# A change to a kernel

A Trainium2 kernel in raw Bass. Each change is traced through the code before it is run; then its result is given, and at the end why.

## The inputs

From the reference program:

~~~python
D_MODEL = 1024
BATCH = 1
SEQ = 256
DEPTH = 2
PLE_DIM = 256
EPS = 1e-6
N_ATTN_HEADS = 8
N_BUCKETS = 32
MAX_DISTANCE = 128
SC_WIDTH = D_MODEL // 2
CONV_WIDTH = 3
SWA_HEADS = N_ATTN_HEADS
SWA_KV_HEADS = 2
SWA_HEAD_DIM = (D_MODEL // 2) // SWA_HEADS
SWA_WINDOW = 128
SWA_BLOCK = 128
SWA_Q_WIDTH = SWA_HEADS * SWA_HEAD_DIM
SWA_KV_WIDTH = SWA_KV_HEADS * SWA_HEAD_DIM
D_IN_EVEN = 3 * SC_WIDTH + SWA_Q_WIDTH + 2 * SWA_KV_WIDTH
MOBA_HEADS = N_ATTN_HEADS
MOBA_HEAD_DIM = D_MODEL // MOBA_HEADS
MOBA_BLOCK = 256
MOBA_TOPK = 3
MOBA_Q_CHUNK = 32
D_FF = ((8 * D_MODEL // 3 + 127) // 128) * 128
N_EXPERTS = 8
TOP_K = 2
D_FF_EXPERT = 7 * D_MODEL // 2
N_EVEN = (DEPTH + 1) // 2
N_ODD = DEPTH // 2
kernel_name = "hybrid_conv_swa_moba_moe_trunk"
_drawn_inputs = setup_inputs
def setup_inputs(seed: int = 0) -> dict:
    key = jax.random.key(seed)
    ks = iter(jax.random.split(key, 40))
    f32 = jnp.float32
    def dense(shape, fan_in):
        return jax.random.normal(next(ks), shape, f32) * (fan_in ** -0.5)
    def gain(shape):
        return 1.0 + 0.05 * jax.random.normal(next(ks), shape, f32)
    return {
        "x": jax.random.normal(next(ks), (BATCH, SEQ, D_MODEL), f32),
        "p": jax.random.normal(next(ks), (DEPTH, BATCH, SEQ, PLE_DIM), f32),
        "rel_bias": 0.5 * jax.random.normal(next(ks), (N_BUCKETS, N_ATTN_HEADS), f32),
        "final_norm": gain((D_MODEL,)),
        "e_norm_mix": gain((N_EVEN, D_MODEL)),
        "e_w_in": dense((N_EVEN, D_MODEL, D_IN_EVEN), D_MODEL),
        "e_conv_w": dense((N_EVEN, CONV_WIDTH, SC_WIDTH), CONV_WIDTH),
        "e_sinks": 0.5 * jax.random.normal(next(ks), (N_EVEN, SWA_HEADS), f32),
        "e_w_out": dense((N_EVEN, SC_WIDTH + SWA_Q_WIDTH, D_MODEL), SC_WIDTH + SWA_Q_WIDTH),
        "e_norm_ffn": gain((N_EVEN, D_MODEL)),
        "e_ffn_gate": dense((N_EVEN, D_MODEL, D_FF), D_MODEL),
        "e_ffn_up": dense((N_EVEN, D_MODEL, D_FF), D_MODEL),
        "e_ffn_down": dense((N_EVEN, D_FF, D_MODEL), D_FF),
        "e_norm_ple": gain((N_EVEN, D_MODEL)),
        "e_ple_gate": dense((N_EVEN, D_MODEL, D_MODEL), D_MODEL),
        "e_ple_proj": dense((N_EVEN, PLE_DIM, D_MODEL), PLE_DIM),
        "o_norm_mix": gain((N_ODD, D_MODEL)),
        "o_w_qkv": dense((N_ODD, D_MODEL, 3 * D_MODEL), D_MODEL),
        "o_w_o": dense((N_ODD, D_MODEL, D_MODEL), D_MODEL),
        "o_norm_ffn": gain((N_ODD, D_MODEL)),
        "o_router": dense((N_ODD, D_MODEL, N_EXPERTS), D_MODEL),
        "o_exp_gate": dense((N_ODD, N_EXPERTS, D_MODEL, D_FF_EXPERT), D_MODEL),
        "o_exp_up": dense((N_ODD, N_EXPERTS, D_MODEL, D_FF_EXPERT), D_MODEL),
        "o_exp_down": dense((N_ODD, N_EXPERTS, D_FF_EXPERT, D_MODEL), D_FF_EXPERT),
        "o_norm_ple": gain((N_ODD, D_MODEL)),
        "o_ple_gate": dense((N_ODD, D_MODEL, D_MODEL), D_MODEL),
        "o_ple_proj": dense((N_ODD, PLE_DIM, D_MODEL), PLE_DIM),
    }
def setup_inputs(seed=0):
    import zlib
    import numpy as np
    out = dict(_drawn_inputs(seed))
    spreads = {}
    factors = {'e_sinks': 4.742, 'o_norm_ple': 66.872, 'e_norm_ple': 3.262, 'o_norm_mix': 2.96}
    for name, (base, spread) in spreads.items():
        noise = np.random.default_rng([zlib.crc32(name.encode()), seed]).standard_normal(out[name].shape)
        drawn = base * np.exp(spread * noise) if base else spread * noise
        out[name] = jnp.asarray(drawn.astype(out[name].dtype))
    for name, factor in factors.items():
        out[name] = (out[name] * factor).astype(out[name].dtype)
    return out
~~~

## The kernel

This version passes the check below. Parts that the changes do not touch are left out, as marked.

~~~python
from contextlib import ExitStack
import numpy as np
import concourse.bass as bass
from concourse import mybir
# ... lines 5 to 10 stand in the diff
P = 128
SEQ, D, HEADS, BUCKETS, PLE = 256, 1024, 8, 32, 256
TT = SEQ // P
KC = D // P
EPS = 1e-6
HALF = 512
MASKED = -1e30
DIAGS = 3 * P
SC = D // 2
SWA_D, SWA_KV, SWA_WINDOW = 64, 2, 128
MOBA_D = D // HEADS
D_FF = 2816
PAIRS = D_FF // (2 * P)
EXPERTS, TOP_K, D_FFE = 8, 2, 3584
BLOCKS = D_FFE // HALF
EXTRA = 3
JOBS = EXPERTS + EXTRA
# ... lines 28 to 37 left out
JOB_TILES = 6 * BLOCKS
# ... lines 39 to 42 left out
C_EIDX = C_BEFORE + EXPERTS * EXPERTS
C_END = C_EIDX + EXPERTS
# ... lines 45 to 64 left out
def trunk(nc, x, p, rel_bias, final_norm, e_norm_mix, e_w_in, e_conv_w, e_sinks, e_w_out,
          e_norm_ffn, e_ffn_gate, e_ffn_up, e_ffn_down, e_norm_ple, e_ple_gate, e_ple_proj,
          o_norm_mix, o_w_qkv, o_w_o, o_norm_ffn, o_router, o_exp_gate, o_exp_up, o_exp_down,
          o_norm_ple, o_ple_gate, o_ple_proj, consts, onehots, out):
# ... lines 69 to 74 stand in the diff
        def sem(name):
            return ctx.enter_context(nc.semaphore(name))
        raw = sb("raw", [P, RAW, TILE])
        w_hi = sb("w_hi", [P, SPLIT, TILE], F32R)
        w_lo = sb("w_lo", [P, SPLIT, TILE], F32R)
        h = sb("h", [P, TT, D])
        xn = sb("xn", [P, TT, D])
        x_hi = sb("x_hi", [P, KC, SEQ], F32R)
        x_lo = sb("x_lo", [P, KC, SEQ], F32R)
        m_hi = sb("m_hi", [P, KC, SEQ], F32R)
        m_lo = sb("m_lo", [P, KC, SEQ], F32R)
# ... lines 86 to 90 left out
        zeros_r = sb("zeros_r", [P, P], F32R)
# ... lines 92 to 103 left out
        work = sb("work", [P, 6 * D])
# ... lines 105 to 107 left out
        p_raw = work[:, 5 * D:6 * D].rearrange("p (l t n) -> p l t n", l=2, t=TT)
        q0T = work[:, 0:D].rearrange("p (j t) -> p j t", j=4)
        k0T = work[:, D:D + SEQ]
        v0 = work[:, D + SEQ:D + 2 * SEQ].rearrange("p (t n) -> p t n", t=TT)
        c_sb = work[:, 1536:2048].rearrange("p (j t) -> p j t", j=2)
        cu = work[:, 2048:2048 + 4 * (SEQ + 2)].rearrange("p (j t) -> p j t", j=4)
        conv_y = work[:, 3200:3712].rearrange("p (j t) -> p j t", j=2)
        conv_a = work[:, 3712:4224].rearrange("p (j t) -> p j t", j=2)
        q1T = work[:, 0:2 * D].rearrange("p (j t) -> p j t", j=HEADS)
        k1T = work[:, 2 * D:4 * D].rearrange("p (j t) -> p j t", j=HEADS)
        v1 = work[:, 4 * D:6 * D].rearrange("p (t n) -> p t n", t=TT)
# ... lines 119 to 124 stand in the diff
        place = work[:, 3 * D + 4 * P:3 * D + 6 * P]
        route = work[:, 4 * D:5 * D]
        logitT = work[0:EXPERTS, 5 * D:5 * D + SEQ]
        hid_hi = [m_hi[:, 2 * i:2 * i + 2] for i in range(2)]
        hid_lo = [m_lo[:, 2 * i:2 * i + 2] for i in range(2)]
        hidT_hi = m_hi[:, 0:2].rearrange("p a (b s) -> p (a b) s", b=2)
        hidT_lo = m_lo[:, 0:2].rearrange("p a (b s) -> p (a b) s", b=2)
# ... lines 132 to 137 stand in the diff
        bank = [ctx.enter_context(nc.psum_tensor(f"bank{i}", [P, HALF], F32)) for i in range(8)]
        tile_loaded = [sem(f"tile_loaded{i}") for i in range(RAW)]
        hi_made, lo_made, tile_used = sem("hi_made"), sem("lo_made"), sem("tile_used")
        x_loaded, cst_loaded = [sem("x_loaded0"), sem("x_loaded1")], sem("cst_loaded")
        diag_in_loaded, aux_loaded = sem("diag_in_loaded"), sem("aux_loaded")
        first_gain_loaded = sem("first_gain_loaded")
        gain_loaded = [sem("gain_loaded0"), sem("gain_loaded1")]
        diag_ready, diag_copied = sem("diag_ready"), sem("diag_copied")
        diag_stored = [sem("diag_stored0"), sem("diag_stored1")]
        bias_loaded = [sem("bias_loaded0"), sem("bias_loaded1")]
        taps_ready, taps_made = sem("taps_ready"), sem("taps_made")
        pT_ready, p_hi_made, p_lo_made = sem("pT_ready"), sem("p_hi_made"), sem("p_lo_made")
        r_hi_made, r_lo_made = sem("r_hi_made"), sem("r_lo_made")
        memsets_done = sem("memsets_done")
        h_ready, squares_made, xn_ready = sem("h_ready"), sem("squares_made"), sem("xn_ready")
        xT_ready, x_hi_made, x_lo_made = sem("xT_ready"), sem("x_hi_made"), sem("x_lo_made")
        vec_step = sem("vec_step")
        q0_made, kv0_made, c_made, b_made = sem("q0_made"), sem("kv0_made"), sem("c_made"), sem("b_made")
        conv_hi_made, conv_lo_made, conv_made = sem("conv_hi_made"), sem("conv_lo_made"), sem("conv_made")
        qkv1_made = sem("qkv1_made")
        scores_ready, negmax_ready, exp_made = sem("scores_ready"), sem("negmax_ready"), sem("exp_made")
        probs_ready, probT_ready, probT_made = sem("probs_ready"), sem("probT_ready"), sem("probT_made")
        oT_ready, oT_hi_made, oT_lo_made = sem("oT_ready"), sem("oT_hi_made"), sem("oT_lo_made")
        silu_made, hid_made = sem("silu_made"), sem("hid_made")
        hid_hi_made, hid_lo_made = sem("hid_hi_made"), sem("hid_lo_made")
        gated_made = sem("gated_made")
        sig_made, proj_made = sem("sig_made"), sem("proj_made")
        logitT_ready, logitT_made = sem("logitT_ready"), sem("logitT_made")
        logits_ready, route_exp_ready, route_exp_made = sem("logits_ready"), sem("route_exp_ready"), sem("route_exp_made")
        chosen_ready, ranks_ready, jobs_ready = sem("chosen_ready"), sem("ranks_ready"), sem("jobs_ready")
        pick_made, gather_ready, xg_hi_made, xg_lo_made = sem("pick_made"), sem("gather_ready"), sem("xg_hi_made"), sem("xg_lo_made")
        job_read = sem("job_read")
        pickT_ready, place_made = sem("pickT_ready"), sem("place_made")
# ... lines 171 to 177 stand in the diff
        def last_job(eng):
            eng.wait_ge(jobs_ready, 1)
            return eng.value_load(job_int[0:1, 3:4], min_val=EXPERTS - 1, max_val=JOBS - 1)
        def each_job(eng, body):
            with eng.Fori(0, EXPERTS - 1) as j:
                body(j)
            last = last_job(eng)
            with eng.If(last > EXPERTS - 1):
                with eng.Fori(EXPERTS - 1, last) as j:
                    body(j)
            body(last, last=True)
            return last + 1
# ... lines 190 to 210 left out
        def _(sp):
# ... lines 212 to 270 left out
            nj = last_job(sp) + 1
# ... lines 272 to 276 left out
            for q in range(4):
                t, cols = q // 2, slice(q % 2 * HALF, (q % 2 + 1) * HALF)
                sp.wait_ge(xn_ready, 4 * 6 + q + 1)
                sp.dma_start(out[0, t * P:(t + 1) * P, cols], xn[:, t, cols]).then_inc(out_stored, 16)
            sp.wait_ge(out_stored, 16 * 4)
        @block.gpsimd
        def _(pool):
# ... lines 284 to 289 left out
            pool.dma_start(sink[:, :], bass.AP(tensor=e_sinks.tensor, offset=0, ap=[[0, P], [1, HEADS]])).then_inc(aux_loaded, 16)
# ... lines 291 to 295 left out
            def store_diagonals(layer):
                pool.dma_start(diag_dram[layer], diag[:, layer * DIAGS:(layer + 1) * DIAGS].unsqueeze(1)
                               .broadcast_to((HEADS, P, DIAGS))).then_inc(diag_stored[layer], 16)
            def load_bias(layer):
                pool.wait_ge(diag_stored[layer], 16)
                for first, col, n in ((P, 0, P), (0, P, 2 * P)):
                    pool.dma_start(bias[:, :, col:col + n],
                                   bass.AP(tensor=diag_dram.tensor, offset=layer * HEADS * P * DIAGS + P - 1 + first,
                                           ap=[[DIAGS - 1, P], [P * DIAGS, HEADS], [1, n]])).then_inc(bias_loaded[layer], 16)
            pool.wait_ge(diag_copied, 2)
            store_diagonals(0)
            load_bias(0)
# ... lines 308 to 316 stand in the diff
               .then_inc(first_gain_loaded, 16)
            act.dma_start(cst[:, :], consts).then_inc(cst_loaded, 16)
            def split(n, slot=None, rounds=None):
                slot = n % RAW if slot is None else slot
                rounds = n // RAW if rounds is None else rounds
                act.wait_ge(tile_loaded[slot], 16 * rounds + 16)
                act.activation(w_hi[:, slot % SPLIT], raw[:, slot], ACT.Copy).then_inc(hi_made, 1)
# ... lines 324 to 328 left out
            def norm(i, between):
                for t in range(TT):
                    for half in range(2):
                        act.wait_ge(*((h_ready, 4 * (i - 1) + 2 * t + half + 1) if i else (x_loaded[t], 16)))
                        at = slice(half * HALF, (half + 1) * HALF)
# ... lines 334 to 338 left out
                for g, half, t, b in norm_groups(i):
                    act.wait_ge(xT_ready, 4 * i + g + 1)
                    act.activation(x_hi[:, 4 * half:4 * half + 4, t * P:(t + 1) * P],
                                   b[:, :].rearrange("p (c t) -> p c t", c=4), ACT.Copy).then_inc(x_hi_made, 1)
            def attention(layer, lead, extra):
# ... lines 344 to 353 left out
                def output(hd):
                    act.wait_ge(oT_ready, first + hd + 1)
                    dst, src = head_out(layer, hd, m_hi)
                    act.activation(dst, src, ACT.Copy).then_inc(oT_hi_made, 1)
# ... lines 358 to 360 left out
                for hd in range(HEADS):
# ... lines 362 to 367 left out
                    act.activation(probT[:, hd % 2], bank[6][:, 0:DIAGS], ACT.Copy).then_inc(probT_made, 1)
# ... lines 369 to 371 left out
            def split_q(n):
                act.wait_ge(tile_loaded[n], 16)
                for dst, src in zip(by_group(w_hi[:, n], True), by_group(raw[:, n], False)):
                    ins = act.activation(dst, src, ACT.Copy)
                ins.then_inc(hi_made, 1)
# ... lines 377 to 379 left out
            for l in range(2):
                act.wait_ge(diag_ready, l + 1)
                act.activation(diag[:, l * DIAGS:(l + 1) * DIAGS], bank[2 + l][0:HEADS, 0:DIAGS], ACT.Copy).then_inc(diag_copied, 1)
            step(Q0_T)
            act.wait_ge(tile_used, Q0_T + 2)
            for j in range(4):
                act.activation(q0T[:, j], bank[j][:, 0:SEQ], ACT.Copy).then_inc(q0_made, 1)
            split(Q0_T + 1 + SPLIT)
            act.wait_ge(tile_used, KV_T + 1)
            act.activation(k0T, bank[4][:, 0:SEQ], ACT.Copy).then_inc(kv0_made, 1)
            act.activation(v0, bank[5][:, 0:SEQ].rearrange("p (t n) -> p t n", t=TT), ACT.Copy).then_inc(kv0_made, 1)
            split(KV_T + SPLIT)
            act.wait_ge(taps_ready, 1)
            act.activation(conv_w[:, :], bank[1][:, 0:12], ACT.Copy).then_inc(taps_made, 1)
            for l in range(2):
                act.wait_ge(pT_ready, l + 1)
                act.activation(p_hi[:, l], bank[6 + l][:, :].rearrange("p (c t) -> p c t", c=2), ACT.Copy).then_inc(p_hi_made, 1)
            act.activation(r_hi[:, :, :], r_raw[:, :, :], ACT.Copy).then_inc(r_hi_made, 1)
# ... lines 398 to 402 left out
            def conv_tile(n):
                act.wait_ge(tile_used, CONV_T + n + 1)
                i, part = n // 3, n % 3
                if part == 0:
                    if i:
                        act.wait_ge(conv_made, 1)
                    act.activation(c_sb, bank[(3 * i) % 4][:, :].rearrange("p (j t) -> p j t", j=2), ACT.Copy).then_inc(c_made, 1)
                if part == 2:
                    act.wait_ge(conv_made, i + 1)
                    act.activation(m_hi[:, 2 * i:2 * i + 2], conv_a, ACT.Copy).then_inc(conv_hi_made, 1)
# ... lines 413 to 418 left out
            def ffn_up(n, i, parity, slot, rounds):
# ... lines 420 to 424 left out
                act.activation(hid_hi[parity], hid.rearrange("p (j t) -> p j t", j=2), ACT.Copy).then_inc(hid_hi_made, 1)
# ... lines 426 to 429 left out
            with act.Fori(0, (PAIRS - 1) // 2) as r:
# ... lines 431 to 433 left out
                    step(n + 2 + 6 * r, (n + 2) % RAW, rounds(n + 2) + r)
            def sigmoids(done, n):
                for b in range(4):
                    wait_sum(act, done, b, n)
                    act.activation(sig[:, b], bank[4 + b][:, :], ACT.Sigmoid).then_inc(sig_made, 1)
            norm(2, lambda: step(PLE0_T - 1))
            for i in range(3):
                step(PLE0_T + i)
            load_table(1, ACT.Sigmoid)
            sigmoids(2, PLE0_T + 4)
            norm(3, lambda: step(PLE0_T + 3))
            load_table(2, ACT.Exp)
# ... lines 446 to 451 stand in the diff
                else:
                    dst, src = v1[:, :, pair * 2 * P:(pair + 1) * 2 * P], bank[i % 4][:, :].rearrange("p (t n) -> p t n", t=TT)
                act.activation(dst, src, ACT.Copy).then_inc(qkv1_made, 1)
# ... lines 455 to 466 left out
            act.activation(logitT, bank[0][0:EXPERTS, 0:SEQ], ACT.Copy).then_inc(logitT_made, 1)
# ... lines 468 to 473 left out
            for b in range(4):
                act.activation(proj1[:, b], bank[b][:, :], ACT.Copy).then_inc(proj_made, 1)
            def gathered(j):
                for half in range(2):
                    act.wait_ge(gather_ready, 2 * j + (half + 1))
                    act.activation(x_hi[:, 4 * half:4 * half + 4, 0:P],
                                   bank[4 + half][:, :].rearrange("p (c t) -> p c t", c=4), ACT.Copy).then_inc(xg_hi_made, 1)
            def expert(j, last=False):
# ... lines 482 to 489 left out
                def silu_of():
                    act.activation(silu, bank[0][:, :], ACT.Silu).then_inc(e_silu_made, 1)
                def hidT_of(b):
                    act.wait_ge(hidT_ready, BLOCKS * j + b + 1)
                    act.activation(hidT_hi, bank[2][:, :].rearrange("p (c t) -> p c t", c=4), ACT.Copy).then_inc(hidT_hi_made, 1)
                st(0)
# ... lines 496 to 503 stand in the diff
                    silu_of()
                    hidT_of(b - 1)
                    for k in range(3):
                        st(k, b)
                hidT_of(BLOCKS - 1)
                st(JOB_TILES - 3)
# ... lines 510 to 520 stand in the diff
            load_table(4, ACT.Sigmoid)
            n = GATE1_T + JOB_TILES * nj
            norm(5, lambda: step(n - 1, (GATE1_T - 1) % RAW, (GATE1_T - 1 + SPLIT) // RAW + (JOB_TILES // RAW) * nj))
            step(n, GATE1_T % RAW, (GATE1_T + SPLIT) // RAW + (JOB_TILES // RAW) * nj)
# ... lines 525 to 527 left out
        @block.tensor
        def _(pe):
            def three(dst, stat_hl, mov_hl, start, stop, tick=None):
                for i, (a, b) in enumerate(PASSES):
                    mm = pe.matmul(dst, stat_hl[a], mov_hl[b], start=start and i == 0, stop=stop and i == 2)
                if tick is not None:
                    mm.then_inc(tick, 1)
# ... lines 535 to 572 left out
            def norm(i):
                for g, half, t, b in norm_groups(i):
                    pe.wait_ge(xn_ready, 4 * i + g + 1)
                    for c in range(4):
                        at = (4 * half + c) * P
                        mm = pe.transpose(b[:, c * P:(c + 1) * P], xn[:, t, at:at + P], ident)
                    mm.then_inc(xT_ready, 1)
            def attention(layer, qT_of, kT_of, v_of, lead, extra, out_tile):
# ... lines 581 to 605 left out
                for hd in range(HEADS):
# ... lines 607 to 611 left out
                    for c in range(3):
                        mm = pe.transpose(bank[6][:, c * P:(c + 1) * P], score[:, a % 2, c * P:(c + 1) * P], ident)
# ... lines 614 to 665 left out
            for l in range(2):
                for c in range(2):
                    for t in range(TT):
                        mm = pe.transpose(bank[6 + l][:, c * SEQ + t * P:c * SEQ + (t + 1) * P],
# ... lines 670 to 681 left out
            for b in range(4, 8):
                for q in range(4):
                    pe.matmul(bank[b][:, q * P:(q + 1) * P], zeros_r[:, :], zeros_r[:, :], start=q == 0, stop=False,
                              skip_group_check=True)
            def acc_down(n, a, slot, last):
                wait_tile(n)
                w = w_tile(slot, D)
                for b in range(4):
                    t, half = b // 2, b % 2
                    for kk in range(2):
                        for i, (s, m) in enumerate(PASSES):
                            mm = pe.matmul(bank[4 + b][:, :], a[s][:, kk, t * P:(t + 1) * P],
                                           w[m][:, kk, half * HALF:(half + 1) * HALF], start=False,
                                           stop=last and (kk, i) == (1, 2), skip_group_check=True)
                    if b == 3:
                        mm.then_inc(tile_used, 1)
                    elif last:
                        mm.then_inc(sum_ready, 1)
# ... lines 700 to 710 left out
            def gate(i, n, at):
# ... lines 712 to 748 left out
            for t in range(TT):
                mm = pe.transpose(bank[4][:, t * EXPERTS:(t + 1) * EXPERTS], logitT[:, t * P:(t + 1) * P],
                                  cst[0:EXPERTS, C_IDENT:C_IDENT + EXPERTS])
            mm.then_inc(logits_ready, 1)
# ... lines 753 to 755 left out
            tri, ones = cst[:, C_TRI:C_TRI + P], cst[:, C_ONES:C_ONES + P]
            chosen = [route[:, 64 + 8 * t:72 + 8 * t] for t in range(TT)]
            pe.matmul(bank[5][:, 0:8], tri, chosen[0], start=True, stop=True)
            pe.matmul(bank[5][:, 8:16], tri, chosen[1], start=True, stop=False)
# ... lines 760 to 776 stand in the diff
            def expert(j, last=False):
                def up(k, b=None):
                    for i in range(4):
                        if b is not None and i == 2:
                            turn(b - 1)
                        n = MOE_T + k + i
                        wait_tile(n + JOB_TILES * j if b is None else n + JOB_TILES * j + 6 * b)
                        if b is None and i < 2:
                            pe.wait_ge(xg_lo_made, 2 * j + (i + 1))
                        w = w_tile(n, HALF)
# ... lines 787 to 793 stand in the diff
                        wait_tile(n + JOB_TILES * j if b is None else n + JOB_TILES * j + 6 * b)
                        w = w_tile(n, D)
                        for half in range(2):
# ... lines 797 to 803 stand in the diff
                            elif stop and i:
                                mm.then_inc(y_ready, 1)
                def turn(b):
                    pe.wait_ge(e_hid_made, BLOCKS * j + b + 1)
                    for c in range(4):
# ... lines 809 to 837 stand in the diff
            steps = [0]
            def link(ins):
                ins.then_inc(vec_step, 1)
                steps[0] += 1
                ve.wait_ge(vec_step, steps[0])
            def split(n, slot=None):
                slot = n % RAW if slot is None else slot % RAW
                ve.wait_ge(hi_made, n + 1)
                ve.tensor_tensor(w_lo[:, slot % SPLIT], raw[:, slot], w_hi[:, slot % SPLIT], ALU.subtract).then_inc(lo_made, 1)
            def norm(i, between=None):
# ... lines 848 to 856 left out
                for half, t in QUARTERS if i < 6 else [(half, t) for t in range(TT) for half in range(2)]:
                    at = slice(half * HALF, (half + 1) * HALF)
                    ve.scalar_tensor_tensor(out=xn[:, t, at], in0=h[:, t, at], scalar=rstd[:, t:t + 1], in1=gain[:, i % 2, at],
                                            op0=ALU.mult, op1=ALU.mult).then_inc(xn_ready, 1)
# ... lines 861 to 864 left out
                for g, half, t, b in norm_groups(i):
                    ve.wait_ge(x_hi_made, 4 * i + g + 1)
                    at = (slice(None), slice(4 * half, 4 * half + 4), slice(t * P, (t + 1) * P))
                    ve.tensor_tensor(x_lo[at], b[:, :].rearrange("p (c t) -> p c t", c=4), x_hi[at],
                                     ALU.subtract).then_inc(x_lo_made, 1)
            def add_banks(first, done, n):
                for t in range(TT):
                    for half in range(2):
                        wait_sum(ve, done, 2 * t + half, n)
                        at = h[:, t, half * HALF:(half + 1) * HALF]
                        ve.tensor_tensor(at, at, bank[first + 2 * t + half][:, :], ALU.add).then_inc(h_ready, 1)
            def attention(layer, scale, lead, extra):
                first = layer * HEADS
                def maxima(hd):
# ... lines 879 to 890 left out
                    else:
                        ve.tensor_scalar(st[:, 1, :], st[:, 0, :], -1.0, None, ALU.mult).then_inc(negmax_ready, 1)
                def output(hd):
                    ve.wait_ge(oT_hi_made, first + hd + 1)
                    dst, src = head_out(layer, hd, m_lo)
                    ve.tensor_tensor(dst, src, head_out(layer, hd, m_hi)[0], ALU.subtract).then_inc(oT_lo_made, 1)
# ... lines 897 to 899 left out
                for hd in range(HEADS):
# ... lines 901 to 907 left out
                    ve.tensor_scalar(s[:, P:DIAGS], s[:, P:DIAGS], st[:, 4, 1:2], None, ALU.mult).then_inc(probs_ready, 1)
# ... lines 909 to 914 left out
            ve.memset(zeros_r[:, :].bitcast(F32), 0.0).then_inc(memsets_done, 1)
# ... lines 916 to 918 left out
            def split_q(n):
                ve.wait_ge(hi_made, n + 1)
                for dst, src, hi in zip(by_group(w_lo[:, n], True), by_group(raw[:, n], False), by_group(w_hi[:, n], True)):
                    ins = ve.tensor_tensor(dst, src, hi, ALU.subtract)
# ... lines 923 to 942 left out
            def conv_tile(n):
# ... lines 944 to 946 left out
                if part == 1:
                    ve.wait_ge(c_made, i + 1)
                    link(ve.tensor_tensor(cu[:, 2 * i:2 * i + 2, 2:SEQ + 2], c_sb, ps, ALU.mult))
                    for tap in range(3):
                        for j in range(2):
                            src, w = cu[:, 2 * i + j, tap:tap + SEQ], conv_w[:, 4 * tap + 2 * i + j:4 * tap + 2 * i + j + 1]
                            if tap == 0:
                                ins = ve.tensor_scalar(conv_y[:, j], src, w, None, ALU.mult)
                            else:
                                ins = ve.scalar_tensor_tensor(out=conv_y[:, j], in0=src, scalar=w, in1=conv_y[:, j],
# ... lines 957 to 976 left out
            def hidden_lo(i, parity):
                ve.wait_ge(hid_hi_made, i + 1)
                ve.tensor_tensor(hid_lo[parity], hid.rearrange("p (j t) -> p j t", j=2), hid_hi[parity],
                                 ALU.subtract).then_inc(hid_lo_made, 1)
# ... lines 981 to 994 left out
            def embed(l, proj):
                for t in range(TT):
                    for half in range(2):
                        b = 2 * t + half
                        ve.wait_ge(sig_made, 4 * l + b + 1)
                        ve.tensor_tensor(sig[:, b], sig[:, b], proj(b), ALU.mult).then_inc(gated_made, 1)
                        ve.wait_ge(gated_made, 4 * l + b + 1)
                        at = h[:, t, half * HALF:(half + 1) * HALF]
                        ve.tensor_tensor(at, at, sig[:, b], ALU.add).then_inc(h_ready, 1)
# ... lines 1004 to 1021 left out
            E = EXPERTS
            R = lambda a, n: route[:, a:a + n]
# ... lines 1024 to 1026 left out
            rank = R(48, 16).rearrange("p (t e) -> p t e", t=TT)
            chosen = R(64, 16).rearrange("p (t e) -> p t e", t=TT)
            gate = R(80, 16).rearrange("p (t e) -> p t e", t=TT)
            pos1 = R(96, 16).rearrange("p (t e) -> p t e", t=TT)
            den, rden = R(112, 2), R(114, 2)
            over, orank, eid = R(116, 8), R(124, 8), R(144, 4)
# ... lines 1033 to 1039 left out
            eidx = cst[:, C_EIDX:C_END]
# ... lines 1041 to 1043 left out
            ve.tensor_scalar(negtop, top, -1.0, None, ALU.mult).then_inc(route_exp_ready, 1)
            for t in range(TT):
                mine = logit[:, t].unsqueeze(2).broadcast_to((P, E, E))
# ... lines 1047 to 1052 left out
            ve.tensor_scalar(chosen, rank, TOP_K - 0.5, None, ALU.is_lt).then_inc(chosen_ready, 1)
            ve.wait_ge(chosen_ready, 1)
            ve.wait_ge(route_exp_made, 2)
            link(ve.tensor_tensor(ex, ex, chosen, ALU.mult))
            link(ve.tensor_reduce(den, ex, AX, ALU.add))
            link(ve.reciprocal(rden, den))
            for t in range(TT):
                link(ve.tensor_scalar(gate[:, t], ex[:, t], rden[:, t:t + 1], None, ALU.mult))
            ve.wait_ge(ranks_ready, 1)
            ve.tensor_scalar(over, bank[5][:, 2 * E:3 * E], P + 0.5, None, ALU.is_gt)
            link(ve.scalar_tensor_tensor(out=pos1, in0=bank[5][:, 0:2 * E].rearrange("p (t e) -> p t e", t=TT),
                                         scalar=1.0, in1=chosen, op0=ALU.add, op1=ALU.mult))
# ... lines 1065 to 1077 stand in the diff
                    ve.wait_ge(xg_hi_made, 2 * j + (half + 1))
# ... lines 1079 to 1089 stand in the diff
                    split(n + JOB_TILES * j if b is None else n + JOB_TILES * j + 6 * b, n)
                def hidden_of(k, b, looped):
                    n = MOE_T + k + 1 + JOB_TILES * j
                    ve.wait_ge(tile_used, n + 6 * b if looped else n)
                    ve.wait_ge(e_silu_made, BLOCKS * j + b + 1)
                    ve.tensor_tensor(hid, silu, bank[1][:, :], ALU.mult).then_inc(e_hid_made, 1)
                def hidT_of(b):
                    ve.wait_ge(hidT_hi_made, BLOCKS * j + b + 1)
                    ve.tensor_tensor(hidT_lo, bank[2][:, :].rearrange("p (c t) -> p c t", c=4), hidT_hi,
                                     ALU.subtract).then_inc(hidT_lo_made, 1)
# ... lines 1100 to 1110 stand in the diff
                    lo(0, b)
# ... lines 1112 to 1117 stand in the diff
                    gathered(j + 1)
# ... lines 1119 to 1129 stand in the diff
            ve.tensor_reduce(orank, tmp, AX, ALU.add)
            link(ve.tensor_reduce(eid[:, 3:4], over, AX, ALU.add))
            for o in range(EXTRA):
                ins = ve.scalar_tensor_tensor(out=is_o[:, o], in0=orank, scalar=float(o), in1=over, op0=ALU.is_equal, op1=ALU.mult)
            link(ins)
            link(ve.tensor_scalar(eid[:, 3:4], eid[:, 3:4], float(EXPERTS - 1), None, ALU.add))
            link(ve.tensor_tensor(eid_terms, is_o, eidx.unsqueeze(1).broadcast_to((P, EXTRA, E)), ALU.mult))
            for q, of in enumerate((pos1, gate)):
                for t in range(TT):
                    ins = ve.tensor_tensor(terms[:, q, t], is_o, of[:, t].unsqueeze(1).broadcast_to((P, EXTRA, E)), ALU.mult)
            link(ins)
            ve.tensor_reduce(eid[:, 0:EXTRA], eid_terms, AX, ALU.add)
            link(ve.tensor_reduce(sums, terms, AX, ALU.add))
            ve.tensor_scalar(jobs[:, E:JOBS, 0].rearrange("p o t -> p t o"), sums[:, 0], -1.0 - P, None, ALU.add)
# ... lines 1144 to 1151 stand in the diff
            embed(1, lambda b: proj1[:, b])
            norm(6)
_INS = ["x", "p", "rel_bias", "final_norm", "e_norm_mix", "e_w_in", "e_conv_w", "e_sinks", "e_w_out",
        "e_norm_ffn", "e_ffn_gate", "e_ffn_up", "e_ffn_down", "e_norm_ple", "e_ple_gate", "e_ple_proj",
# ... lines 1156 to 1169 left out
~~~

## The check

Each version is built for the chip and then run in the instruction-level simulator with its race detector on. The run must end, and the outputs must be finite and agree with the reference within bounds. A version can fail by a data race, a semaphore race, a deadlock, NaN or inf, wrong values, a read of memory that it has not written, or a refusal by the build. The simulator fills memory that was never written with NaN and refuses most reads of bytes that still belong to an earlier tile.

## Change 1, to the kernel above

~~~diff
--- before.py
+++ after.py
@@ -5,6 +5,7 @@
 F32 = mybir.dt.float32
 F32R = mybir.dt.float32r
 I32 = mybir.dt.int32
+U32 = mybir.dt.uint32
 ALU = mybir.AluOpType
 ACT = mybir.ActivationFunctionType
 AX = mybir.AxisListType.X
@@ -69,6 +70,8 @@
     gains = [e_norm_mix[0:1], e_norm_ffn[0:1], e_norm_ple[0:1], o_norm_mix[0:1], o_norm_ffn[0:1],
              o_norm_ple[0:1], final_norm.rearrange("(a d) -> a d", a=1)]
     diag_dram = nc.dram_tensor("diag_scratch", (2, HEADS, P, DIAGS), F32, kind="Internal").ap()
+    xg_dram = nc.dram_tensor("xg_scratch", (JOBS * P, D), F32, kind="Internal").ap()
+    y_dram = nc.dram_tensor("y_scratch", (JOBS * P, D), F32, kind="Internal").ap()
     with ExitStack() as ctx:
         def sb(name, shape, dt=F32):
             return ctx.enter_context(nc.sbuf_tensor(name, shape, dt))
@@ -119,6 +122,9 @@
         silu = work[:, 0:HALF]
         hid = work[:, HALF:2 * HALF]
         sig = work[:, 2 * D:4 * D].rearrange("p (b n) -> p b n", b=4)
+        xg_sb = work[:, D:2 * D]
+        zero_rows = work[:, 4 * D:5 * D]
+        y_of = [[xn[:, 0], xn[:, 1]], [work[:, D:2 * D], work[:, 5 * D:6 * D]]]
         y_sb = work[:, 2 * D:3 * D]
         pick = work[:, 3 * D:3 * D + 2 * P].rearrange("p (t s) -> p t s", t=TT)
         pick_g = work[:, 3 * D + 2 * P:3 * D + 4 * P].rearrange("p (t s) -> p t s", t=TT)
@@ -132,6 +138,8 @@
         jobs = sb("jobs", [P, JOBS + 1, 2, TT])
         job = sb("job", [P, 1, 2, TT])
         job_int = sb("job_int", [1, 4], I32)
+        row_of = sb("row_of", [P, TOP_K, TT], U32)
+        gate_of = sb("gate_of", [P, TOP_K, TT])
         table_probe = sb("table_probe", [1, 5])
         ident = cst[:, C_IDENT:C_IDENT + P]
         iota = cst[:, C_IOTA:C_IOTA + P]
@@ -171,7 +179,10 @@
         e_silu_made, e_hid_made = sem("e_silu_made"), sem("e_hid_made")
         hidT_ready, hidT_hi_made, hidT_lo_made = sem("hidT_ready"), sem("hidT_hi_made"), sem("hidT_lo_made")
         y_ready = sem("y_ready")
-        y_made, scatter_ready, scatter_added = sem("y_made"), sem("scatter_ready"), sem("scatter_added")
+        y_made, scatter_ready = sem("y_made"), sem("scatter_ready")
+        zero_rows_made, xg_zeroed, rows_made = sem("zero_rows_made"), sem("xg_zeroed"), sem("rows_made")
+        xg_scattered, xg_loaded = sem("xg_scattered"), sem("xg_loaded")
+        y_stored, y_gathered = sem("y_stored"), sem("y_gathered")
         out_stored = sem("out_stored")
         sum_ready = sem("sum_ready")
         block = ctx.enter_context(nc.Block())
@@ -308,9 +319,38 @@
             store_diagonals(1)
             pool.wait_ge(negmax_ready, HEADS)
             load_bias(1)
+            def route_rows():
+                pool.wait_ge(xg_zeroed, 16)
+                pool.wait_ge(rows_made, 1)
+                for k in range(TOP_K):
+                    for t in range(TT):
+                        pool.indirect_dma_start(xg_dram, bass.IndirectOffsetOnAxis(ap=row_of[:, k, t:t + 1], axis=0),
+                                                xn[:, t], None).then_inc(xg_scattered, 16)
+                pool.wait_ge(xg_scattered, 16 * TOP_K * TT)
+                def rows(j, last=False):
+                    pool.wait_ge(gather_ready, 2 * j + 2)
+                    if not last:
+                        pool.dma_start(xg_sb, xg_dram[bass.ds((j + 1) * P, P), :]).then_inc(xg_loaded, 16)
+                        return
+                    pool.wait_ge(y_stored, 16 * j + 16)
+                    for k in range(TOP_K):
+                        for t in range(TT):
+                            pool.indirect_dma_start(y_of[k][t], None, y_dram,
+                                                    bass.IndirectOffsetOnAxis(ap=row_of[:, k, t:t + 1], axis=0))\
+                                .then_inc(y_gathered, 16)
+                each_job(pool, rows)
             for i in range(2, 7):
                 pool.wait_ge(xn_ready, 4 * (i - 1))
                 load_gain(i)
+                if i == 3:
+                    pool.memset(zero_rows, 0.0).then_inc(zero_rows_made, 1)
+                    pool.wait_ge(zero_rows_made, 1)
+                    pool.dma_start(xg_dram.rearrange("(j p) d -> p j d", p=P),
+                                   zero_rows.unsqueeze(1).broadcast_to((P, JOBS, D))).then_inc(xg_zeroed, 16)
+                    pool.dma_start(y_dram[(EXPERTS - 1) * P:, :].rearrange("(j p) d -> p j d", p=P),
+                                   zero_rows.unsqueeze(1).broadcast_to((P, EXTRA + 1, D))).then_inc(y_stored, 16)
+                if i == 5:
+                    route_rows()
         @block.scalar
         def _(act):
             act.dma_start(gain[:, 0], bass.AP(tensor=gains[0].tensor, offset=gains[0].offset, ap=[[0, P], [1, D]]))\
@@ -446,6 +486,9 @@
             split(PLE0_T + 4 + SPLIT)
             def qkv_tile(i):
                 act.wait_ge(tile_used, QKV_T + i + 1)
+                if i == 2:
+                    act.wait_ge(xg_zeroed, 16)
+                    act.wait_ge(y_stored, 16)
                 pair, part = i // 3, i % 3
                 if part < 2:
                     dst, src = (q1T, k1T)[part][:, 2 * pair:2 * pair + 2], bank[i % 4][:, :].rearrange("p (j t) -> p j t", j=2)
@@ -496,8 +539,9 @@
                 st(1)
                 silu_of()
                 st(2)
-                act.wait_ge(pickT_ready, j + 1)
-                act.activation(place, bank[3][:, 0:2 * P], ACT.Copy).then_inc(place_made, 1)
+                if last:
+                    act.wait_ge(pickT_ready, 1)
+                    act.activation(place, bank[3][:, 0:2 * P], ACT.Copy).then_inc(place_made, 1)
                 with act.Fori(1, BLOCKS) as b:
                     for k in range(-3, 0):
                         st(k, b)
@@ -510,11 +554,14 @@
                 if not last:
                     gathered(j + 1)
                 st(JOB_TILES - 2)
+                act.wait_ge(y_stored, 16 * j + 16)
                 for half in range(2):
                     act.wait_ge(*((tile_used, done + (MOE_T + JOB_TILES)) if half else (y_ready, j + 1)))
                     act.activation(y_sb[:, half * HALF:(half + 1) * HALF], bank[6 + half][:, :], ACT.Copy).then_inc(y_made, 1)
                 if not last:
                     st(JOB_TILES - 1)
+                    act.wait_ge(y_made, 2 * j + 2)
+                    act.dma_start(y_dram[bass.ds(j * P, P), :], y_sb).then_inc(y_stored, 16)
             gathered(0)
             split(PROJ1_T + SPLIT)
             nj = each_job(act, expert)
@@ -760,17 +807,23 @@
             pe.matmul(bank[5][:, 8:16], ones, chosen[0], start=False, stop=True)
             pe.matmul(bank[5][:, 16:24], ones, chosen[0], start=True, stop=False)
             pe.matmul(bank[5][:, 16:24], ones, chosen[1], start=False, stop=True).then_inc(ranks_ready, 1)
-            def gather(j):
-                pe.wait_ge(pick_made, j + 1)
+            def gather_first():
+                pe.wait_ge(pick_made, 1)
                 for c in range(KC):
                     for t in range(TT):
                         mm = pe.matmul(bank[4 + c // 4][:, (c % 4) * P:(c % 4 + 1) * P], xn[:, t, c * P:(c + 1) * P],
                                        pick[:, t], start=t == 0, stop=t == TT - 1)
                     if c % 4 == 3:
                         mm.then_inc(gather_ready, 1)
+            def turn_rows(j):
+                pe.wait_ge(xg_loaded, 16 * j)
+                for c in range(KC):
+                    mm = pe.transpose(bank[4 + c // 4][:, (c % 4) * P:(c % 4 + 1) * P], xg_sb[:, c * P:(c + 1) * P], ident)
+                    if c % 4 == 3:
+                        mm.then_inc(gather_ready, 1)
             def scatter(j):
                 pe.wait_ge(y_made, 2 * j + 2)
-                pe.wait_ge(place_made, j + 1)
+                pe.wait_ge(place_made, 1)
                 for q in range(4):
                     pe.matmul(bank[2 + q][:, :], place[:, (q // 2) * P:(q // 2 + 1) * P],
                               y_sb[:, (q % 2) * HALF:(q % 2 + 1) * HALF], start=True, stop=True).then_inc(scatter_ready, 1)
@@ -787,7 +840,7 @@
                         for kk in range(4):
                             three(bank[i // 2][:, :], both(XHL, ALL, 4 * (i % 2) + kk, slice(0, P)), both(w, ALL, kk),
                                   (i % 2, kk) == (0, 0), (i % 2, kk) == (1, 3), tile_used if kk == 3 else None)
-                def down(k, b, prev, stop):
+                def down(k, b, prev, start, stop):
                     pe.wait_ge(hidT_lo_made, BLOCKS * j + prev + 1)
                     for i in range(2):
                         n = MOE_T + k + i
@@ -797,7 +850,8 @@
                             for kk in range(2):
                                 for q, (s, m) in enumerate(PASSES):
                                     mm = pe.matmul(bank[6 + half][:, :], (hidT_hi, hidT_lo)[s][:, 2 * i + kk, :],
-                                                   w[m][:, kk, half * HALF:(half + 1) * HALF], start=False,
+                                                   w[m][:, kk, half * HALF:(half + 1) * HALF],
+                                                   start=start and (i, kk, q) == (0, 0, 0),
                                                    stop=stop and (i, kk, q) == (1, 1, 2), skip_group_check=True)
                             if half:
                                 mm.then_inc(tile_used, 1)
@@ -809,29 +863,26 @@
                         mm = pe.transpose(bank[2][:, c * P:(c + 1) * P], hid[:, c * P:(c + 1) * P], ident)
                     mm.then_inc(hidT_ready, 1)
                 up(0)
-                scatter(j)
-                for half in range(2):
-                    for q in range(4):
-                        pe.matmul(bank[6 + half][:, q * P:(q + 1) * P], zeros_r[:, :], zeros_r[:, :], start=q == 0,
-                                  stop=False, skip_group_check=True)
-                pe.wait_ge(scatter_added, 4 * j + 2)
-                for t in range(TT):
-                    mm = pe.transpose(bank[3][:, t * P:(t + 1) * P], pick_g[:, t], ident)
-                mm.then_inc(pickT_ready, 1)
-                with pe.Fori(1, BLOCKS) as b:
+                if last:
+                    pe.wait_ge(pick_made, 2)
+                    for t in range(TT):
+                        mm = pe.transpose(bank[3][:, t * P:(t + 1) * P], pick_g[:, t], ident)
+                    mm.then_inc(pickT_ready, 1)
+                up(-2, 1)
+                pe.wait_ge(y_stored, 16 * j + 16)
+                down(2, 1, 0, True, False)
+                with pe.Fori(2, BLOCKS) as b:
                     up(-2, b)
-                    down(2, b, b - 1, False)
+                    down(2, b, b - 1, False, False)
                 turn(BLOCKS - 1)
                 if not last:
-                    pe.wait_ge(scatter_added, 4 * j + 4)
-                    gather(j + 1)
-                down(JOB_TILES - 2, None, BLOCKS - 1, True)
+                    turn_rows(j + 1)
+                down(JOB_TILES - 2, None, BLOCKS - 1, False, True)
             down_tile(PROJ1_T, PHL, 0, 0, True, True, chunks=(1,))
-            gather(0)
+            gather_first()
             pe.wait_ge(proj_made, 4)
             nj = each_job(pe, expert)
-            pe.wait_ge(scatter_added, 4 * nj)
-            scatter(nj)
+            scatter(nj - 1)
             gate(5, GATE1_T + JOB_TILES * nj, GATE1_T)
         @block.vector
         def _(ve):
@@ -1065,13 +1116,14 @@
             for t in range(TT):
                 ve.tensor_scalar(jobs[:, 0:E, 0, t], pos1[:, t], -1.0, None, ALU.add)
                 link(ve.tensor_copy(jobs[:, 0:E, 1, t], gate[:, t]))
-            def picks(j):
+            def picks(j, gated):
                 ve.tensor_copy(job[:, :, :, :], jobs[:, bass.ds(j, 1), :, :]).then_inc(job_read, 1)
-                ve.wait_ge(job_read, j + 1)
+                ve.wait_ge(job_read, 1 + gated)
                 for t in range(TT):
-                    ve.tensor_scalar(pick_g[:, t], iota, job[:, 0, 0, t:t + 1], job[:, 0, 1, t:t + 1], ALU.is_equal, ALU.mult)
-                for t in range(TT):
-                    ins = ve.tensor_scalar(pick[:, t], iota, job[:, 0, 0, t:t + 1], None, ALU.is_equal)
+                    if gated:
+                        ins = ve.tensor_scalar(pick_g[:, t], iota, job[:, 0, 0, t:t + 1], job[:, 0, 1, t:t + 1], ALU.is_equal, ALU.mult)
+                    else:
+                        ins = ve.tensor_scalar(pick[:, t], iota, job[:, 0, 0, t:t + 1], None, ALU.is_equal)
                 ins.then_inc(pick_made, 1)
             def gathered(j):
                 for half in range(2):
@@ -1079,11 +1131,16 @@
                     at = x_lo[:, 4 * half:4 * half + 4, 0:P]
                     ve.tensor_tensor(at, bank[4 + half][:, :].rearrange("p (c t) -> p c t", c=4),
                                      x_hi[:, 4 * half:4 * half + 4, 0:P], ALU.subtract).then_inc(xg_lo_made, 1)
-            def scattered(j, quarters, last=False):
-                for q in quarters:
-                    ve.wait_ge(scatter_ready, 4 * j + (q + 1))
+            def scattered():
+                for q in range(4):
+                    ve.wait_ge(scatter_ready, q + 1)
                     at = h[:, q // 2, (q % 2) * HALF:(q % 2 + 1) * HALF]
-                    ve.tensor_tensor(at, at, bank[2 + q][:, :], ALU.add).then_inc(h_ready if last else scatter_added, 1)
+                    ve.tensor_tensor(at, at, bank[2 + q][:, :], ALU.add).then_inc(h_ready, 1)
+            def add_rows(t, k):
+                if (t, k) == (0, 0):
+                    ve.wait_ge(y_gathered, 16 * TOP_K * TT)
+                link(ve.scalar_tensor_tensor(out=h[:, t], in0=y_of[k][t], scalar=gate_of[:, k, t:t + 1], in1=h[:, t],
+                                             op0=ALU.mult, op1=ALU.add))
             def expert(j, last=False):
                 def lo(k, b=None):
                     n = MOE_T + k + SPLIT
@@ -1100,11 +1157,9 @@
                 for k in range(3):
                     lo(k)
                 hidden_of(3, 0, False)
-                scattered(j, range(4))
-                if not last:
-                    ve.wait_ge(place_made, j + 2)
-                    picks(j + 1)
-                with ve.Fori(1, BLOCKS) as b:
+                if last:
+                    picks(j, True)
+                def block(b):
                     for k in range(-3, 0):
                         lo(k, b)
                     hidT_of(b - 1)
@@ -1112,6 +1167,14 @@
                     hidden_of(1, b, True)
                     lo(1, b)
                     lo(2, b)
+                if last:
+                    for b in range(1, BLOCKS):
+                        block(b)
+                        if b > BLOCKS - 5:
+                            add_rows(*divmod(b - (BLOCKS - 4), 2))
+                else:
+                    with ve.Fori(1, BLOCKS) as b:
+                        block(b)
                 hidT_of(BLOCKS - 1)
                 lo(JOB_TILES - 3)
                 if not last:
@@ -1119,11 +1182,8 @@
                 lo(JOB_TILES - 2)
                 if not last:
                     lo(JOB_TILES - 1)
-            picks(0)
+            picks(0, False)
             split(OUT1_T + 3 + SPLIT)
-            ve.memset(y_sb[:, 0:HALF], 0.0).then_inc(y_made, 1)
-            ve.memset(y_sb[:, HALF:D], 0.0).then_inc(y_made, 1)
-            ve.memset(place, 0.0).then_inc(place_made, 1)
             gathered(0)
             split(PROJ1_T + SPLIT)
             link(ve.tensor_tensor(tmp, before, over.unsqueeze(1).broadcast_to((P, E, E)), ALU.mult))
@@ -1144,8 +1204,29 @@
             ve.tensor_copy(jobs[:, E:JOBS, 1].rearrange("p o t -> p t o"), sums[:, 1])
             link(ve.memset(jobs[:, JOBS], -1.0))
             ve.tensor_copy(job_int[:, :], eid[0:1, :]).then_inc(jobs_ready, 1)
+            spill = R(672, 16).rearrange("p (t e) -> p t e", t=TT)
+            home = R(688, 16).rearrange("p (t e) -> p t e", t=TT)
+            mine = R(704, 32).rearrange("p (k t e) -> p k t e", k=TOP_K, t=TT)
+            picked = R(736, 32).rearrange("p (k t e) -> p k t e", k=TOP_K, t=TT)
+            gated = R(768, 32).rearrange("p (k t e) -> p k t e", k=TOP_K, t=TT)
+            shift, rows = R(800, 8), R(808, 4).rearrange("p (k t) -> p k t", k=TOP_K)
+            ve.tensor_scalar(spill, pos1, P + 0.5, None, ALU.is_gt)
+            for k in range(TOP_K):
+                ve.tensor_scalar(mine[:, k], rank, float(k), None, ALU.is_equal)
+            link(ve.tensor_tensor(shift, orank, eidx, ALU.subtract))
+            link(ve.scalar_tensor_tensor(out=home, in0=shift.unsqueeze(1).broadcast_to((P, TT, E)), scalar=float(EXPERTS - 1),
+                                         in1=spill, op0=ALU.add, op1=ALU.mult))
+            link(ve.tensor_tensor(home, home, eidx.unsqueeze(1).broadcast_to((P, TT, E)), ALU.add))
+            link(ve.scalar_tensor_tensor(out=home, in0=home, scalar=float(P), in1=pos1, op0=ALU.mult, op1=ALU.add))
+            for k in range(TOP_K):
+                ve.tensor_tensor(picked[:, k], mine[:, k], home, ALU.mult)
+                ins = ve.tensor_tensor(gated[:, k], mine[:, k], gate, ALU.mult)
+            link(ins)
+            ve.tensor_reduce(gate_of[:, :, :], gated, AX, ALU.add)
+            link(ve.tensor_reduce(rows, picked, AX, ALU.add))
+            ve.tensor_scalar(row_of[:, :, :], rows, -1.0, None, ALU.add).then_inc(rows_made, 1)
             nj = each_job(ve, expert)
-            scattered(nj, range(4), last=True)
+            scattered()
             norm(5)
             split(GATE1_T + SPLIT - 1 + JOB_TILES * nj, GATE1_T + SPLIT - 1)
             split(GATE1_T + SPLIT + JOB_TILES * nj, GATE1_T + SPLIT)
~~~

### Trace

1. The hunks in order.
- `U32`; DRAM `xg_dram`, `y_dram`, each 1408 x 1024.
- Views of `work`: `xg_sb` (D:2D), `zero_rows` (4D:5D); `y_of` covers `xn`, D:2D and 5D:6D.
- Small tiles `row_of`, `gate_of`. `scatter_added` goes; new semaphores for zeroing, rows, scatter, load, store and gather.
- Pool: zeroing at i=3; `route_rows` at i=5, with indirect DMAs and row loads.
- Act: waits before `v1`; `place` only in the last job; a store of `y_sb` per job.
- PE: `turn_rows` replaces `gather`; `down` gets `start`; the per-job `scatter`, the zero matmuls and the `scatter_added` waits go; block 1 is peeled.
- DVE: `picks` only twice, `add_rows`, row arithmetic at `route` 672:812, one final `scattered`.

2. Zeroing. Does `zero_rows` overwrite live bytes? It covers 4096:5120, and `conv_a` ends at 4224. Pool has waited for `xn_ready` >= 8, so norm 1 is done. That norm follows the output projection, which consumed the split of `conv_a`. The next printed writer is `v1` at i=2, behind `act.wait_ge(xg_zeroed, 16)` and `act.wait_ge(y_stored, 16)`. Closed for the printed views.

3. Row arithmetic. Does a spilled token reach the right job? For orank 0 and pos1 = 129, `home` is (0 - e + 7) + e = 7. The row is then 7*128 + 129 - 1 = 1024, the first row of job 8. An unspilled token of expert 2 at pos1 = 1 gets 2*128 + 0 = 256. Both are right. Each scatter takes one `k` and one `t`, and the rows of its tokens are distinct, so the skill's page on DMA, which requires unique indices within one DMA, is satisfied. The indices are written before `rows_made`, which Pool awaits.

4. `y_stored` counts. Zeroing gives 16. Act waits for 16*j+16 before overwriting `y_sb` for job j and then issues one store. At j=0 the wait is 16, at j=3 it is 64, at j=7 it is 128 = 16 + 7*16. Each wait needs every earlier DMA complete, so increments of two stores never mix. The last job is not stored; its rows stay zero because zeroing starts at row 7*128 and covers four jobs. `scatter(nj - 1)` supplies that job through `place`. Every job is counted once.

5. `xg_sb`. `rows(j)` loads job j+1 after `gather_ready` >= 2j+2, so the previous `turn_rows` has read the buffer. PE waits for `xg_loaded` >= 16*j in `turn_rows(j)`: job 1 needs 16, job 7 needs 112. One load is in flight at a time. `y_of[1][0]` reuses these bytes only after the last turn. `xn` is overwritten by the gather only after `gather_ready` and `xg_scattered` have been met. Closed.

6. Accumulation in banks 6 and 7. With `start=start and (i, kk, q) == (0, 0, 0)`, each half has exactly one starting matmul, 512 columns wide, covering its whole bank. As the Trainium skill's page on PSUM says, that clears the written bits of the bank and the later ones add. Before it, `pe.wait_ge(y_stored, 16 * j + 16)` orders job j-1's copy out of banks 6 and 7, since its store followed `y_made`. That wait stands after `up(-2, 1)`, so it protects `down` only.

7. What waits left PE between `up(0)` and the next `up`? The old sequence had `scatter(j)` and `pe.wait_ge(scatter_added, 4 * j + 2)`. On DVE `scattered` stood after `hidden_of(3, 0, False)`, which waits for `e_silu_made`. So the old wait also ordered PE behind the first block's `silu_of`, the read of `bank[0]`. The new sequence is `up(0)`, for the last job the `pick_made` part, then `up(-2, 1)`. In `up`, i=0 and i=1 write `bank[0]`, and `turn(b - 1)`, with its `e_hid_made` wait, comes only at i=2.

8. Does `wait_tile` of the first tile replace that order? The tile is MOE_T + (-2) + 0 + 6 = MOE_T+4. SPLIT decides. A tile holds four kk groups of 512 columns, or two of D, so 2048 elements, and the 1024 x 1024 final gate takes four tiles, GATE1_T to GATE1_T+3. DVE's last split is `split(GATE1_T + SPLIT + JOB_TILES * nj, GATE1_T + SPLIT)`, directly followed by `embed`; hence SPLIT = 3. DVE's `lo(k)` is tile MOE_T+k+3, so `lo(1)` is tile MOE_T+4 and precedes `hidden_of`. On Act, `split(PROJ1_T + SPLIT)` precedes the experts, then `st(0)`, `st(1)`, `silu_of()`, `st(2)` follow, in step with DVE's `lo(0)`, `lo(1)`, `lo(2)`. Tile MOE_T+4 is therefore made by `st(1)`, one instruction before the silu, and not by `st(2)`. The body of `st` is left out, but the printed order of tiles fixes this.

9. Job 0 by hand. PE finishes tiles 0 and 1 into `bank[0]`. Act performs `st(1)` (tile 4) and starts `silu` from `bank[0]`. DVE makes `lo(1)` for tile 4 without needing the silu. PE performs tiles 2 and 3 into `bank[1]`, finds tile 4's high and low parts ready, and issues a starting matmul into `bank[0]`. No printed wait makes it follow the silu read. Tile 5, made by `st(2)`, comes after the silu, but PE waits for it only at i=1, after tile 4's twelve matmuls. The duration of tiles 2 and 3 may separate the accesses in time; that is no order.

10. Middle and last trips. For b=2, the first tile is MOE_T+10 = `st(1, 1)`, which stands after `silu_of` of block 1 in Act's loop; that trip closes. For the last job, `pe.wait_ge(pick_made, 2)` follows DVE's `picks(j, True)`, after `hidden_of`; it closes too. Every earlier job, j = 0 to at least 6, lacks an order at block 1. The Trainium skill's page on PSUM calls a TensorE write and a ScalarE read of one bank and quadrant at once a collision that the hardware does not arbitrate.

11. Remaining places. `place` is written once, with `place_made` = 1 awaited. `pick_made` reaches 2, and `job_read` is awaited at 1 and 2. `add_rows` runs at b = 3 to 6 as (0,0), (0,1), (1,0), (1,1), behind `y_gathered` >= 64. Pool's gathers depend on stores of earlier jobs only, so no cycle shows.

12. Weighing. Routing and accumulation hold in the printed lines. The removed `scatter_added` wait leaves `bank[0]` written by PE at tile MOE_T+4 while Act's first silu of the same job may still read it. The gap exists on every schedule of the non-last jobs. The forecast is a race report on that PSUM bank; the remaining doubt is the unseen body of `wait_tile`.

Verdict before the run: it fails with a data race (chance of passing: 14 in 100).

### Result

The version failed with a data race.

~~~text
PsumBankConflict: PSUM bank conflict (core 0): PE WRITE(bank0) and the earlier Activation READ(bank0) both use PSUM bank 0, partitions 0-31, and nothing orders them: the earlier instruction is Activation instruction #257 and engine PE is only synchronized with Activation instructions through #256.
Prior Instruction I-1079 : ACT Activation out=[dt.float32@work_set:[[6144, 128], [1, 512]]] in=[dt.float32@bank0_set:[[512, 128], [1, 512]], 0, 1, 0] func=ActivationFunctionType.Silu  update:S[e_silu_made]++1
Current Instruction I-3931 :  PE Matmult wait:S[lo_made]>=R[PE_tmp_3928] out=[dt.float32@bank0_set:[[512, 128], [1, 512]]] in=[dt.float32r@w_lo_set:[[6144, 128], [1, 512]], dt.float32r@x_hi_set:[[2048, 128], [1, 128]]] start_tensor_calc=True stop_tensor_calc=False tile_size=(128, 128) tile_position=(0, 0) 
~~~

## Why change 1 failed

Another version passed the same check. Against the failing version (the hunks that bear on the fault; 4 others are left out):

~~~diff
--- before.py
+++ after.py
@@ -540,15 +535,25 @@
                 silu_of()
                 st(2)
                 if last:
+                    act.wait_ge(y_stored, 16 * j + 16)
+                    act.sem_inc(y_rows_stored, 1)
                     act.wait_ge(pickT_ready, 1)
                     act.activation(place, bank[3][:, 0:2 * P], ACT.Copy).then_inc(place_made, 1)
-                with act.Fori(1, BLOCKS) as b:
+                def block(b):
                     for k in range(-3, 0):
                         st(k, b)
+                    act.wait_ge(e_hid_made, BLOCKS * j + b)
                     silu_of()
                     hidT_of(b - 1)
                     for k in range(3):
                         st(k, b)
+                with act.Fori(1, 4) as b:
+                    block(b)
+                if not last:
+                    act.wait_ge(xg_scattered, 16 * TOP_K * TT)
+                    act.dma_start(xg_sb, xg_dram[bass.ds((j + 1) * P, P), :]).then_inc(xg_loaded, 16)
+                with act.Fori(4, BLOCKS) as b:
+                    block(b)
                 hidT_of(BLOCKS - 1)
                 st(JOB_TILES - 3)
                 if not last:
@@ -868,6 +873,7 @@
                     for t in range(TT):
                         mm = pe.transpose(bank[3][:, t * P:(t + 1) * P], pick_g[:, t], ident)
                     mm.then_inc(pickT_ready, 1)
+                pe.wait_ge(e_silu_made, BLOCKS * j + 1)
                 up(-2, 1)
                 pe.wait_ge(y_stored, 16 * j + 16)
                 down(2, 1, 0, True, False)
~~~

The message pairs Act's first silu of a job (`silu_of()` reading `bank[0]`, Activation #257) with a starting PE matmul into `bank[0]`, very likely the first of `up(-2, 1)`.

That matmul's tile is MOE_T - 2 + 6 = MOE_T+4. With SPLIT = 3, Act makes it in `st(1)`, printed immediately before `silu_of()`; this fits "only synchronized with Activation instructions through #256". DVE's `lo(1)` makes its low part before `hidden_of(3, 0, False)`, so `lo_made` does not imply the silu either. `turn(0)` waits for `e_hid_made` only at i == 2, after two tiles have gone into `bank[0]`.

In the passing kernel the same order of tiles was safe. `pe.wait_ge(scatter_added, 4 * j + 2)` needed DVE's `scattered`, which followed `hidden_of`, which waits for `e_silu_made`. The change deleted that wait.

The cure is `pe.wait_ge(e_silu_made, BLOCKS * j + 1)` before `up(-2, 1)`; it orders the read itself. `act.wait_ge(e_hid_made, BLOCKS * j + b)` covers a sibling left by the same removal: block 1's silu could overwrite `silu` before `hidden_of` for block 0 read it.

The deciding rule, that accesses by two engines to one PSUM bank need an order, is in the message and the skill's PSUM page. An overlap on a chip would raise a collision and spoil data, but tiles 2 and 3 lie between, so whether it occurs is not run.

The trace in hindsight. Step 7 found the lost order and steps 8 and 9 decided it: tile MOE_T+4 comes from `st(1)`, one Act instruction before the silu, just as #256 and #257 show. SPLIT = 3 recounts: a 1024 x 1024 gate is four tiles and the last split is `GATE1_T + SPLIT`. Step 10 also holds: MOE_T+10 is `st(1, 1)`, after block 1's silu.

Step 8 leaned on the left-out body of `st`, and step 12 left `wait_tile` open. The result settles both for this pair, since PE was synchronized no further than #256.

The trace did not name the `silu` buffer hazard between Act and DVE, which the passing version guards. It named no second fault.

To carry over. When a change removes a wait or peels a loop's first trip, list what the old wait implied through other engines' program order, and check whether each prefetched tile's ready semaphore is raised before or after the read of the bank which that tile's matmul overwrites.
